# A change to a kernel

A Trainium2 kernel in raw Bass. Each change is traced through the code before it is run; then its result is given, and at the end why.

## The inputs

From the reference program:

~~~python
D_MODEL = 1024
BATCH = 1
SEQ = 512
DEPTH = 2
D_MIX = 1024
MLA_HEADS = 6
MLA_Q_RANK = 256
MLA_KV_RANK = 128
MLA_NOPE = 64
MLA_ROPE = 32
MLA_V = 64
ROPE_THETA = 10000.0
POOL_WINDOWS = (2, 4, 8, 16)
POOL_GROUP = 64
POOL_WIDTH = POOL_GROUP * len(POOL_WINDOWS)
FOX_HEADS = 6
FOX_HEAD_DIM = 64
FOX_GATE_BIAS_INIT = 2.0
BLOCK_Q = 128
D_FF = 2816
EPS = 1e-6
IN_Q_A = MLA_Q_RANK
IN_KV_A = MLA_KV_RANK
IN_K_ROPE = MLA_ROPE
IN_POOL = POOL_WIDTH
IN_FOX_QKV = 3 * FOX_HEADS * FOX_HEAD_DIM
IN_FOX_F = FOX_HEADS
N_IN = IN_Q_A + IN_KV_A + IN_K_ROPE + IN_POOL + IN_FOX_QKV + IN_FOX_F
DEPTH_2 = 1
HEAD_DIM = 64
ATTN_WIDTH = 3 * D_MODEL // 8
ATTN_HEADS = ATTN_WIDTH // HEAD_DIM
ATTN_GROUPS = ((128, 1), (512, 4), (2048, 16))
ATTN_HEADS_PER_GROUP = ATTN_HEADS // len(ATTN_GROUPS)
RWKV_WIDTH = 3 * D_MODEL // 8
RWKV_HEADS = RWKV_WIDTH // HEAD_DIM
DECAY_LORA = 64
AAA_LORA = 64
GATE_LORA = 128
RWKV_IN = 3 * RWKV_WIDTH + DECAY_LORA + AAA_LORA + GATE_LORA
def setup_inputs(seed=0):
    out = dict(first_inputs(seed))
    for name, value in second_inputs(seed + 1).items():
        if name != "x":
            out[name + "_2"] = value
    return out
def setup_inputs(seed=0):
    import zlib
    import numpy as np
    out = dict(_drawn_inputs(seed))
    spreads = {}
    factors = {'q_a_norm': 7.133, 'kv_a_norm': 4.736}
    for name, (base, spread) in spreads.items():
        noise = np.random.default_rng([zlib.crc32(name.encode()), seed]).standard_normal(out[name].shape)
        drawn = base * np.exp(spread * noise) if base else spread * noise
        out[name] = jnp.asarray(drawn.astype(out[name].dtype))
    for name, factor in factors.items():
        out[name] = (out[name] * factor).astype(out[name].dtype)
    return out
~~~

## The kernel

This version passes the check below. Parts that the changes do not touch are left out, as marked.

~~~python
from contextlib import ExitStack
import concourse.bass as bass
from concourse import mybir
ALU = mybir.AluOpType
ACT = mybir.ActivationFunctionType
AX = mybir.AxisListType
F32 = mybir.dt.float32
BF16 = mybir.dt.bfloat16
F32R = mybir.dt.float32r
P = 128
S = 512
D = 1024
KD = D // P
FF = 2816
NJ = FF // P
HALF = D // 2
LAYERS = 2
EPS = 1e-6
NT = S // P
QR, KVR, ROPE, NOPE = 256, 128, 32, 64
HEADS = 6
HD = 64
MLA_SCALE = (NOPE + ROPE) ** -0.5
# ... lines 24 to 30 stand in the diff
C_W = 2308
M_QB, M_KV, M_PW = 0, 1536, 2304
M_W = 2560
G_N1, G_NM, G_N2, G_QA, G_KVA, G_PS, G_FB, G_FIN = 0, 8, 16, 24, 26, 27, 29, 30
# ... lines 35 to 38 left out
B2_ITEMS = 24
UNITS2 = 6 * NT
W2_WA, W2_G, W2_GV, W2_GG, W2_C, W2_B = 0, 384, 768, 1280, 1792, 2048
(H_NM, H_NF, H_FIN, H_MIX, H_W0, H_A0, H_KK, H_KA, H_RK, H_LW, H_LB, H_AR, H_AI, H_LS, H_D) = (
    0, 8, 16, 24, 35, 38, 41, 44, 47, 50, 53, 56, 64, 72, 80)
# ... lines 44 to 53 left out
def done(steps, name, t, p):
# ... lines 55 to 57 left out
PI_LO = TWO_PI - PI_HI
ROUND = 12582912.0
# ... lines 60 to 65 stand in the diff
        self.eng, self.sem, self.base, self.steps, self.k = eng, sem, base, steps, 0
    def __call__(self, ins):
        self.k += 1
        ins.then_inc(self.sem, 1)
        self.eng.wait_ge(self.sem, self.base + self.k)
    def end(self):
        assert self.k == self.steps, (self.k, self.steps)
def used(n):
    return n + 3
def build(nc, t_in, out):
    with ExitStack() as ctx:
        def sb(name, shape, dt=F32):
            return ctx.enter_context(nc.sbuf_tensor(name, shape, dt))
        def sem(name):
# ... lines 80 to 96 stand in the diff
        cstb = sb("cstb", [P, 4, P], BF16)
        scr = sb("scr", [P, 6720])
        tmp = scr[:, 0:6 * S].rearrange("p (a c) -> p a c", a=6)
# ... lines 100 to 104 left out
        ones = cst[:, C_ONE:C_ONE + P]
        cos = cst[:, C_COS:C_COS + S]
        sin = cst[:, C_SIN:C_SIN + S]
        eps = cst[:, C_EPS:C_EPS + 1]
        h_hi = highs[:, 0:8, :]
# ... lines 110 to 115 stand in the diff
        pt = [d2[:, 14 + 4 * b:18 + 4 * b, :] for b in range(2)]
# ... lines 117 to 120 left out
        ring_in = [sem("ring_in0"), sem("ring_in1")]
# ... lines 122 to 125 left out
        ring_free = sem("ring_free")
        wdr_free = sem("wdr_free")
        sq_ready = sem("sq_ready")
# ... lines 129 to 132 left out
        h_ready = sem("h_ready")
        x_upd = sem("x_upd")
        h_high = sem("h_high")
        h_split = sem("h_split")
        ring_high = sem("ring_high")
        ring_split = sem("ring_split")
        wd_high = sem("wd_high")
        wd_split = sem("wd_split")
# ... lines 141 to 146 stand in the diff
        down_ready = sem("down_ready")
        p_kv = sem("p_kv")
# ... lines 149 to 151 left out
        p_foxv = sem("p_foxv")
# ... lines 153 to 163 left out
        pool_out = sem("pool_out")
# ... lines 165 to 184 left out
        y_put = sem("y_put")
        wout_ready = sem("wout_ready")
# ... lines 187 to 260 left out
        g2s = sb("g2s", [P, G2_W])
        dvec = sb("dvec", [P, 3, 8])
        dstat = sb("dstat", [P, 3, 24])
        core = [d2[:, 14:22, :].rearrange("p a b -> p (a b)")[:, 0:3328], scr[:, 0:3328], scr[:, 3328:6656]]
        zst = d2[:, 14:22, :].rearrange("p a b -> p (a b)")[:, 3328:4096].rearrange("p (q s c) -> p q s c", q=3, s=4)
        R = {n: i for i, n in enumerate(
            ("N", "E1", "E2", "Nt", "Mak", "Mrb", "Mrk", "N2", "N2t", "Ya", "Yb", "N4", "N4t"))}
# ... lines 268 to 280 left out
        wgu, wd1, wd2, wmix, wsmall = t_in["wgu"], t_in["wd1"], t_in["wd2"], t_in["wmix"], t_in["wsmall"]
        block = ctx.enter_context(nc.Block())
        def mm(o, w, r, start, stop):
            return nc.tensor.matmul(o, w, r, start=start, stop=stop, skip_group_check=True)
        @block.sync
        def _(sp):
            sp.dma_start(x[:, :, :], t_in["x"]).then_inc(x_in, 16)
            def gu_item(f, j, s, n):
                sp.wait_ge(ring_free, n + 1)
                sp.dma_start(ring[:, s, 0:2 * KD * P], wgu[f, j]).then_inc(ring_in[s], 16)
            def wd_item(f, j, s, n):
                sp.wait_ge(wdr_free, n + 1)
                sp.dma_start(wdr[:, s, :], wd1[f, j]).then_inc(wdr_in[s], 16)
            def swiglu(f, n0):
                with sp.Fori(0, NJ // 2) as jj:
                    for s in range(2):
                        gu_item(f, 2 * jj + s, s, n0 + 2 * jj + s)
                        wd_item(f, 2 * jj + s, s, f * NJ + 2 * jj + s)
                for i in range(6):
                    sp.wait_ge(ring_free, n0 + NJ + i + 1)
# ... lines 301 to 308 stand in the diff
                swiglu(2 * l + 1, l * LAYER_ITEMS + FFN_ITEMS + MIX_ITEMS)
            base = LAYERS * LAYER_ITEMS
            last = ["xg", "v0", "v1", "v2", "aq2", "ak2", "av2", "su1"]
            for i in range(8):
                if i < 2:
                    sp.wait_ge(ring_free, base + i + 1)
                else:
                    sp.wait_ge(made, NUM[last[i - 2]] + 1)
                sp.dma_start(ring[:, i % 2, :], t_in["wmix2"][i]).then_inc(ring_in[i % 2], 16)
            for i in range(12):
                if i < 2:
                    sp.wait_ge(made, NUM[last[6 + i]] + 1)
                else:
                    sp.wait_ge(branch_mm, 2 * (i - 2) + 2)
                sp.dma_start(ring[:, i % 2, :], t_in["wmix2"][8 + i]).then_inc(ring_in[i % 2], 16)
            for i in range(4):
                if i < 2:
                    sp.wait_ge(branch_mm, 2 * (10 + i) + 2)
                else:
                    sp.wait_ge(out2_ready, 2 * (i - 2) + 2)
                sp.dma_start(ring[:, i % 2, :], t_in["wmix2"][20 + i]).then_inc(ring_in[i % 2], 16)
            sp.wait_ge(out2_ready, KD)
            swiglu(2 * LAYERS, base)
            sp.wait_ge(x_upd, 88)
            sp.dma_start(out, x[:, :, :]).then_inc(out_done, 16)
            sp.wait_ge(out_done, 16)
        @block.tensor
        def _(pe):
            pe.sem_inc(ring_free, 2)
            pe.sem_inc(wdr_free, 2)
            pe.wait_ge(cst_in, 16)
            pe.wait_ge(cstb_in, 16)
            def norm(n):
                for k in range(KD):
                    pe.wait_ge(sq_ready, 8 * n + k + 1)
                    last = mm(psum[:, 4, :], ones, h[:, k, :], k == 0, k == KD - 1)
                last.then_inc(sumsq_ready, 1)
            def mm3(o, w, r, start, stop):
# ... lines 347 to 358 stand in the diff
                    last.then_inc(ring_free if g else gate_ready, 1)
            def down1(j, s, f, start, stop):
                pe.wait_ge(wd_split, f * NJ + j + 1)
                pe.wait_ge(hid_split, 2 * f * NJ + j + 1)
                for m in range(4):
                    c = slice(m * P, (m + 1) * P)
                    last = mm3(psum[:, 4 + m, :], (wd_hi[:, s, c], wdr_lo[:, s, c]),
                               (hid_hi[:, s, :], hid_lo[:, s, :]), start, stop)
                    if m == 3:
# ... lines 368 to 388 stand in the diff
                        last = mm3(psum[:, m, :], (gu_hi[:, i % 2, c], ring_lo[:, i % 2, c]),
                                   (hid_hi[:, k % 2, :], hid_lo[:, k % 2, :]), k == 0, k == NJ - 1)
                        if m == 3:
                            last.then_inc(ring_free if k % 4 == 3 or k == NJ - 1 else hid_used, 1)
                        elif k == NJ - 1:
# ... lines 394 to 407 stand in the diff
                w = item(1, 256)
                project(3, w, 0, 128, p_qa)
                project(4, w, 128, 128, ring_free)
# ... lines 411 to 414 left out
                mm(psum[:, 5, :], ones, tmp[:, 0, :], True, True).then_inc(lat_ss, 1)
                pe.wait_ge(lat_sq, 3 * l + 3)
                mm(psum[:, 6, :], ones, tmp[:, 1, :], True, False)
                mm(psum[:, 6, :], ones, tmp[:, 2, :], False, True).then_inc(lat_ss, 1)
                for p in range(3):
# ... lines 420 to 424 left out
                    if p == 2:
                        pe.wait_ge(foxq_put, 6 * l + 2)
# ... lines 427 to 439 stand in the diff
                pe.wait_ge(foxk_put, 6 * l + 4)
# ... lines 441 to 485 left out
                def attend(a):
# ... lines 487 to 493 stand in the diff
                                  vt[a // HEADS][:, t, c:c + HD], pt[a % 2][:, t, t * P:S], t == 0, t == NT - 1)
# ... lines 495 to 504 left out
                for t in range(2):
                    for g in range(2):
                        r = slice(HD * g, HD * g + HD)
                        last = mm(psum[r, 7, :] if t else psum[r, 0, :], mixw[r, M_PW + HD * t:M_PW + HD * t + HD],
# ... lines 509 to 531 stand in the diff
            pe.wait_ge(mixw2_in, 32)
            hn = 24 * LAYERS
            for k in range(KD):
                pe.wait_ge(h_ready, hn + k + 1)
            def ring_item(i, cols):
                pe.wait_ge(ring_in[i % 2], (base // 2 + i // 2 + 1) * 16)
# ... lines 538 to 548 left out
            def head_sum(name, src, ready, value):
                pe.wait_ge(ready, value)
# ... lines 551 to 559 left out
            lo, hi = slice(0, 64), slice(64, 128)
# ... lines 561 to 787 left out
            def merge(branch, m):
                q = branch * KD + m
                item, half = 8 + q // 2, q % 2
# ... lines 791 to 845 left out
            for m in range(KD):
                item = 20 + m // 2
                if m % 2 == 0:
                    pe.wait_ge(ring_in[item % 2], (base // 2 + item // 2 + 1) * 16)
                if m == 0:
                    pe.wait_ge(merged_put, 3 * KD)
                w = ring[:, item % 2, (m % 2) * D:(m % 2 + 1) * D].rearrange("p (k c) -> p k c", k=KD)
                for k in range(KD):
# ... lines 854 to 860 stand in the diff
            act.dma_start(cst[:, :], t_in["cst"]).then_inc(cst_in, 16)
            act.dma_start(gains[:, :, :], t_in["gains"]).then_inc(gains_in, 16)
            act.dma_start(g2s[:, :], t_in["g2s"]).then_inc(gains_in, 16)
            act.wait_ge(cst_in, 16)
            act.wait_ge(gains_in, 32)
            act.wait_ge(x_in, 16)
            def norm(n, early=None):
                for k in range(KD):
                    act.wait_ge(x_upd, 8 * n + k + 1)
                    nc.scalar.activation(h[:, k, :], x[:, k, :], ACT.Square).then_inc(sq_ready, 1)
                if early is not None:
# ... lines 872 to 882 stand in the diff
            def swiglu(f, n0, free0):
                with act.Fori(0, NJ // 2) as jj:
                    for s in range(2):
                        j = 2 * jj + s
                        act.wait_ge(ring_in[1 - s], n0 * 8 + 16 * jj + 16 + 16 * s)
                        nc.scalar.activation(gu_hi[:, 1 - s, 0:2 * KD * P], ring[:, 1 - s, 0:2 * KD * P], ACT.Copy)\
                            .then_inc(ring_high, 1)
                        act.wait_ge(wdr_in[s], 16 * (f * (NJ // 2) + jj + 1))
                        nc.scalar.activation(wd_hi[:, s, :], wdr[:, s, :], ACT.Copy).then_inc(wd_high, 1)
                        act.wait_ge(gate_ready, f * NJ + j + 1)
                        nc.scalar.activation(probs[:, s, :], psum[:, s, :], ACT.Silu).then_inc(silu_ready, 1)
                        act.wait_ge(wdr_free, f * NJ + j + 1)
                        act.wait_ge(hid_ready, f * NJ + j + 1)
                        nc.scalar.activation(hid_hi[:, s, :], hid[:, j, :], ACT.Copy).then_inc(hid_high, 1)
                for k in range(NJ):
                    if k < 2:
                        act.wait_ge(wdr_free, used(f * NJ + NJ - 2 + k))
                    elif (k - 2) % 4 == 3:
                        act.wait_ge(ring_free, used(free0 + NJ + (k - 2) // 4))
                    else:
                        act.wait_ge(hid_used, f * (NJ - 6) + (k - 2) - (k - 2) // 4 + 1)
                    nc.scalar.activation(hid_hi[:, k % 2, :], hid[:, k, :], ACT.Copy).then_inc(hid_high, 1)
                    if k in NEXT_ITEM:
                        i = NEXT_ITEM[k]
                        split_ring(NJ + i, i % 2, n0, DOWN_COLS[i])
# ... lines 908 to 917 stand in the diff
                for t in range(2):
                    if t:
                        act.wait_ge(ring_free, used(n0 + 2))
# ... lines 921 to 926 stand in the diff
                nc.scalar.activation(tmp[:, 1, :], psum[:, 6, :], ACT.Sqrt, bias=eps, scale=1.0 / QR).then_inc(lat_rms, 1)
                g = slice(64, 70)
                act.wait_ge(fz_ready, l + 1)
                nc.scalar.activation(wdr[g, 0, :], probs[g, 1, :], ACT.Exp, scale=-1.0).then_inc(astep, 1)
# ... lines 931 to 945 stand in the diff
                    nc.scalar.activation(hid[0:NOPE, a, :], psum[0:NOPE, (7, 0)[a % 2], :], ACT.Copy,
                                         scale=MLA_SCALE).then_inc(mlaqn_put, 1)
                for t in range(NT):
                    act.wait_ge(p_mlav, 4 * l + t + 1)
                    nc.scalar.activation(vt[0][:, t, :], psum[:, (4, 1, 2, 3)[t], 0:384], ACT.Copy).then_inc(mlav_put, 1)
                def put_turned(u):
# ... lines 952 to 955 left out
                    nc.scalar.activation(pt[a % 2][:, 0:i + 1, i * P:(i + 1) * P],
                                         psum[:, 3 + u % 2, 0:(i + 1) * P].rearrange("p (t c) -> p t c", t=i + 1),
# ... lines 958 to 964 stand in the diff
                        n = (u % NT + 1) * P
# ... lines 966 to 970 left out
                    if u >= 2:
# ... lines 972 to 990 stand in the diff
            act.dma_start(mixw[:, :], t_in["wsmall2"]).then_inc(mixw2_in, 16)
            act.dma_start(c2, t_in["cst2"]).then_inc(mixw2_in, 16)
            def read_out(name, out_, in_, func=ACT.Copy, **kw):
                act.wait_ge(made, NUM[name] + 1)
                nc.scalar.activation(out_, in_, func, **kw).then_inc(read, 1)
            def bank(name):
# ... lines 997 to 1003 left out
            def prep(p):
# ... lines 1005 to 1011 left out
                nc.scalar.activation(tmp[:, 1, :], tmp[:, 0, :], ACT.Square).then_inc(kk_sq, 1)
# ... lines 1013 to 1083 left out
            for t in range(NT):
                for name in ACT_STEPS:
                    for p in range(3):
# ... lines 1087 to 1092 left out
                        act.wait_ge(rw_mm, done(MM_STEPS, src[0], t, p))
                        nc.scalar.activation(src[1], src[2], ACT.Copy).then_inc(rw_act, 1)
            for p in range(3):
                act.wait_ge(gn_in, p + 1)
                nc.scalar.activation(tmp[:, 3 + p, :], tmp[:, p, :], ACT.Square).then_inc(gn_act, 1)
# ... lines 1098 to 1106 left out
            for m in range(2):
                act.wait_ge(s_gl, m + 1)
                nc.scalar.activation(hid[:, 14 + m, :], hid[:, 12 + m, :], ACT.Square).then_inc(s_gla, 1)
# ... lines 1110 to 1113 left out
                act.wait_ge(glu_mm, 3 + m)
                nc.scalar.activation(hid[:, 16 + m, :], psum[:, 2 + m, :], ACT.Sigmoid).then_inc(glu_act, 1)
# ... lines 1116 to 1122 stand in the diff
        def _(dve):
            nc.vector.memset(upad[:, :, :], 0.0).then_inc(pads_zero, 1)
# ... lines 1125 to 1130 left out
            def norm(n, gain, into, split=None):
                dve.wait_ge(rms_ready, n + 1)
                nc.vector.reciprocal(tmp[:, 1, :], tmp[:, 0, :]).then_inc(rstd_ready, 1)
                dve.wait_ge(rstd_ready, n + 1)
                for k in range(KD):
                    nc.vector.scalar_tensor_tensor(out=into[:, k, :], in0=x[:, k, :], scalar=gain[:, k:k + 1],
                                                   in1=tmp[:, 1, :], op0=ALU.mult, op1=ALU.mult)\
                        .then_inc(h_ready if into is h else x_upd, 1)
                    if split is not None and k:
                        split(k - 1)
                if split is not None:
                    split(KD - 1)
            def residual(order, scale):
                for m, bank, ready, value in order:
                    dve.wait_ge(ready, value)
                    nc.vector.scalar_tensor_tensor(out=x[:, m, :], in0=psum[:, bank, :], scalar=scale, in1=x[:, m, :],
# ... lines 1147 to 1166 stand in the diff
                        dve.wait_ge(silu_ready, f * NJ + j + 1)
                        dve.wait_ge(ring_free, used(n0 + j))
                        nc.vector.tensor_tensor(hid[:, j, :], probs[:, s, :], psum[:, 2 + s, :], ALU.mult)\
                            .then_inc(hid_ready, 1)
                        dve.wait_ge(hid_high, 2 * f * NJ + j + 1)
                        low(hid_lo[:, s, :], hid[:, j, :], hid_hi[:, s, :].bitcast(F32), hid_split)
                for k in range(NJ):
                    dve.wait_ge(hid_high, (2 * f + 1) * NJ + k + 1)
# ... lines 1175 to 1181 stand in the diff
                         + [(4 + m, m, down_ready, 6 * f + m + 4) for m in range(3)]
                         + [(7, 3, ring_free, used(n0 + FFN_ITEMS - 1))], scale)
# ... lines 1184 to 1189 stand in the diff
                nc.vector.tensor_tensor(probs[64:96, 0, :], probs[0:32, 0, :], probs[0:32, 2, :], ALU.add).then_inc(kr_done, 1)
                g = slice(64, 70)
                step(nc.vector.tensor_scalar(probs[g, 2, :], psum[g, 2, :], gains[g, l, G_FB:G_FB + 1], None, ALU.add))
# ... lines 1193 to 1198 stand in the diff
                                               in1=tmp[:, 0, :], op0=ALU.mult, op1=ALU.mult).then_inc(lat_n, 1)
# ... lines 1200 to 1206 left out
                step(nc.vector.tensor_tensor(probs[g, 2, :], probs[g, 2, :], wdr[g, 1, :], ALU.subtract))
# ... lines 1208 to 1217 stand in the diff
                    b = a % 2
# ... lines 1219 to 1235 left out
                def normalise(u):
                    n = (u % NT + 1) * P
                    dve.wait_ge(expd, UNITS * l + u + 1)
                    nc.vector.reciprocal(stat[:, u % 3, 2:3], stat[:, u % 3, 1:2]).then_inc(rsum, 1)
# ... lines 1240 to 1259 stand in the diff
            base = LAYERS * LAYER_ITEMS
# ... lines 1261 to 1264 left out
            def mix(name, o):
# ... lines 1266 to 1270 left out
                STT(out=o, in0=o, scalar=g2s[:, c:c + 1], in1=z, op0=ALU.mult, op1=ALU.add).then_inc(mixed, 1)
# ... lines 1272 to 1363 left out
            def powers(tab, n_max):
                n = 1
                while n < n_max:
                    c0, s0 = tab[:, 0, :, 1:n + 1], tab[:, 1, :, 1:n + 1]
# ... lines 1368 to 1549 left out
            for q in range(2 * KD, 3 * KD):
# ... lines 1551 to 1557 stand in the diff
        def _(pool):
            pool.dma_start(cstb[:, :, :], t_in["cstb"]).then_inc(cstb_in, 16)
            pool.wait_ge(cst_in, 16)
            with pool.Fori(0, LAYERS) as l:
# ... lines 1562 to 1581 left out
                lo, hi = slice(0, 64), slice(64, 128)
# ... lines 1583 to 1634 left out
def pack_inputs(a):
# ... lines 1636 to 1639 left out
    def tiles(w):
        return w.reshape(-1, P, w.shape[1]).transpose(1, 0, 2)
    gus, d1s, d2s = [], [], []
    def ffn(gu, down):
# ... lines 1644 to 1649 left out
        d2s.append(second.reshape(6, 4, P, HALF).transpose(0, 2, 1, 3).reshape(6, P, 4 * HALF))
    for l in range(LAYERS):
        ffn(a["ffn1_w_gu"][l], a["ffn1_w_down"][l])
# ... lines 1653 to 1659 stand in the diff
        w = a["w_in"][l]
        kr = w[:, 384:416]
        fox = w[:, 672:1824]
# ... lines 1663 to 1673 stand in the diff
        wkv = a["w_kv_b"][l].reshape(KVR, HEADS, 2, 64)
        small[l, :, M_KV:M_KV + 768] = wkv.transpose(0, 2, 1, 3).reshape(KVR, -1)
        small[l, :, M_PW:M_PW + 128] = a["pool_w"][l].reshape(2, P, 64).transpose(1, 0, 2).reshape(P, -1)
# ... lines 1677 to 1711 left out
    items = [lora]
# ... lines 1713 to 1731 left out
    for i, n in enumerate(("re", "im")):
# ... lines 1733 to 1735 left out
        for g in range(16):
            r = 16 * (g % 8)
            c0 = W2_B + (g // 8 * 2 + i) * P + 64 * (g % 2)
# ... lines 1739 to 1749 left out
    low = j < i
# ... lines 1751 to 1760 left out
def kernel(**inputs):
# ... lines 1762 to 1766 left out
    t_in = {k: nc.dram_tensor("in_" + k, v.shape, mybir.dt.from_np(v.dtype), kind="ExternalInput").ap()
# ... lines 1768 to 1773 left out
~~~

## The check

Each version is built for the chip and then run in the instruction-level simulator with its race detector on. The run must end, and the outputs must be finite and agree with the reference within bounds. A version can fail by a data race, a semaphore race, a deadlock, NaN or inf, wrong values, a read of memory that it has not written, or a refusal by the build. The simulator fills memory that was never written with NaN and refuses most reads of bytes that still belong to an earlier tile. The race detector takes semaphore waits and drains, with what follows from them, as order. Queue order serves between TensorE's matmuls and transposes, except in the row-tile case below; on another engine it does not order a compute instruction's write after an earlier compute instruction's read, whatever the distance. It also counts as data races, when nothing orders them, two engines on one PSUM bank and 32-partition quadrant, reads included; two matmuls from different row tiles of one tiling mode into one bank and quadrant; and two Pool instructions in which different Q7 cores both read or both write the same 16 partitions, the cores being counted from each operand's start partition. A wait on an engine's compute instruction covers its earlier compute instructions. Most reads of SBUF or PSUM bytes last written under another tensor's name are refused, padding included.

## Change 1, to the kernel above

~~~diff
--- before.py
+++ after.py
@@ -24,7 +24,9 @@
 FOX_SCALE = HD ** -0.5
 UNITS = 2 * HEADS * NT
 SLOT = 8 * 384
-MIX_ITEMS = 10
+MIX_COLS = [198, 256, 256, 256, 256, 256, 256, 128]
+MIX_OUT = 4
+MIX_ITEMS = len(MIX_COLS) + MIX_OUT
 FFN_ITEMS = NJ + 6
 LAYER_ITEMS = 2 * FFN_ITEMS + MIX_ITEMS
 C_ID, C_ONE, C_COS, C_SIN, C_RC, C_EPS = 0, 128, 256, 768, 1280, 2304
@@ -60,6 +62,7 @@
 GELU_C = 0.7978845608028654
 W_STEPS = 283
 DOWN_COLS = [4 * HALF] * 5 + [2 * HALF]
+OUT_SPLIT = {30: 8, 34: 9}
 NEXT_ITEM = {1: 1, 7: 2, 11: 3, 15: 4, 19: 5}
 class Chain:
     def __init__(self, eng, sem, base, steps):
@@ -80,17 +83,18 @@
             return ctx.enter_context(nc.semaphore(name))
         psum = ctx.enter_context(nc.psum_tensor("psum", [P, 8, 512], F32))
         x = sb("x", [P, KD, S])
-        hid = sb("hid", [P, 24, S])
         with ExitStack() as whole:
-            h, ring, wdr, d2 = (whole.enter_context(nc.sbuf_tensor(n, shape, F32)) for n, shape in (
+            h, ring, wdr, d2, hid = (whole.enter_context(nc.sbuf_tensor(n, shape, F32)) for n, shape in (
                 ("h", [P, KD, S]),
                 ("ring", [P, 2, SLOT]),
                 ("wdr", [P, 2, HALF]),
-                ("d2", [P, 22, S])))
+                ("d2", [P, 22, S]),
+                ("hid", [P, 24, S])))
         h_lo = sb("h_lo", [P, KD, S], F32R)
         ring_lo = sb("ring_lo", [P, 2, SLOT], F32R)
         wdr_lo = sb("wdr_lo", [P, 2, HALF], F32R)
         highs = sb("highs", [P, 22, S], F32R)
+        hid_r = sb("hid_r", [P, 24, S], F32R)
         mixw = sb("mixw", [P, M_W])
         gains = sb("gains", [P, LAYERS, G_W])
         cst = sb("cst", [P, C_W])
@@ -110,6 +114,9 @@
         gu_hi = highs[:, 8:16, :].rearrange("p a b -> p (a b)").rearrange("p (s c) -> p s c", s=2)
         hid_hi, hid_lo = highs[:, 16:18, :], highs[:, 18:20, :]
         wd_hi = highs[:, 20:22, :]
+        mix_hi = [highs[:, 14 + 4 * b:18 + 4 * b, :].rearrange("p a b -> p (a b)") for b in range(2)]
+        out_hi = [hid_r[:, 12 * b:12 * b + 4, :].rearrange("p a b -> p (a b)") for b in range(2)]
+        y_hi, y_lo = h_lo, highs[:, 0:8, :]
         y = d2[:, 0:8, :]
         vt = [d2[:, 8 + 3 * b:11 + 3 * b, :].rearrange("p a b -> p (a b)").rearrange(
             "p (t c) -> p t c", t=NT) for b in range(2)]
@@ -141,6 +148,7 @@
         hid_high = sem("hid_high")
         hid_split = sem("hid_split")
         hid_used = sem("hid_used")
+        y_split = sem("y_split")
         gate_ready = sem("gate_ready")
         silu_ready = sem("silu_ready")
         hid_ready = sem("hid_ready")
@@ -301,8 +309,9 @@
                     sp.dma_start(ring[:, i % 2, 0:DOWN_COLS[i]], wd2[f, i][:, 0:DOWN_COLS[i]]).then_inc(ring_in[i % 2], 16)
             def mixer(l, n0):
                 for i in range(MIX_ITEMS):
+                    c = 2 * D if i >= len(MIX_COLS) else KD * MIX_COLS[i]
                     sp.wait_ge(ring_free, n0 + i + 1)
-                    sp.dma_start(ring[:, i % 2, :], wmix[l, i]).then_inc(ring_in[i % 2], 16)
+                    sp.dma_start(ring[:, i % 2, 0:c], wmix[l, i][:, 0:c]).then_inc(ring_in[i % 2], 16)
             with sp.Fori(0, LAYERS) as l:
                 swiglu(2 * l, l * LAYER_ITEMS)
                 mixer(l, l * LAYER_ITEMS + FFN_ITEMS)
@@ -347,12 +356,12 @@
                 mm(o, w[0], r[0], start, False)
                 mm(o, w[0], r[1], False, False)
                 return mm(o, w[1], r[0], False, stop)
-            def gate_up(j, s, f, first=False):
-                pe.wait_ge(ring_split, f * FFN_ITEMS + j + 1)
+            def gate_up(j, s, n0, first=None):
+                pe.wait_ge(ring_split, n0 + j + 1)
                 for g in range(2):
                     for k in range(KD):
-                        if first and g == 0:
-                            pe.wait_ge(h_split, KD * f + k + 1)
+                        if first is not None and g == 0:
+                            pe.wait_ge(h_split, first + k + 1)
                         c = slice((g * KD + k) * P, (g * KD + k + 1) * P)
                         last = mm3(psum[:, 2 * g + s, :], (gu_hi[:, s, c], ring_lo[:, s, c]),
                                    (h_hi[:, k, :], h_lo[:, k, :]), k == 0, k == KD - 1)
@@ -368,21 +377,21 @@
                         last.then_inc(wdr_free, 1)
                     elif stop:
                         last.then_inc(down_ready, 1)
-            def swiglu(f):
-                gate_up(0, 0, f, first=True)
-                gate_up(1, 1, f)
+            def swiglu(f, n0, h0):
+                gate_up(0, 0, n0, first=h0)
+                gate_up(1, 1, n0)
                 down1(0, 0, f, True, False)
                 with pe.Fori(1, NJ // 2) as jj:
                     for s in range(2):
                         j = 2 * jj + s
                         pe.wait_ge(hid_ready, f * NJ + j - 1)
-                        gate_up(j, s, f)
+                        gate_up(j, s, n0)
                         down1(j - 1, 1 - s, f, False, False)
                 down1(NJ - 1, 1, f, False, True)
                 for k in range(NJ):
                     i = k // 4
                     if k % 4 == 0:
-                        pe.wait_ge(ring_split, f * FFN_ITEMS + NJ + i + 1)
+                        pe.wait_ge(ring_split, n0 + NJ + i + 1)
                     pe.wait_ge(hid_split, (2 * f + 1) * NJ + k + 1)
                     for m in range(4):
                         c = slice((k % 4) * HALF + m * P, (k % 4) * HALF + (m + 1) * P)
@@ -394,14 +403,16 @@
                             last.then_inc(down_ready, 1)
             def mixer(l, n0):
                 def item(i, cols):
-                    pe.wait_ge(ring_in[i % 2], n0 * 8 + 8 * (i - i % 2) + 16)
-                    return ring[:, i % 2, 0:KD * cols].rearrange("p (k c) -> p k c", k=KD)
+                    pe.wait_ge(ring_split, n0 + i + 1)
+                    return [w[:, 0:KD * cols].rearrange("p (k c) -> p k c", k=KD)
+                            for w in (mix_hi[i % 2], ring_lo[:, i % 2, :])]
                 def project(bank, w, c0, m, done):
                     for k in range(KD):
-                        last = mm(psum[0:m, bank, :], w[:, k, c0:c0 + m], h[:, k, :], k == 0, k == KD - 1)
+                        if done is p_kv:
+                            pe.wait_ge(h_split, 24 * l + 8 + k + 1)
+                        last = mm3(psum[0:m, bank, :], (w[0][:, k, c0:c0 + m], w[1][:, k, c0:c0 + m]),
+                                   (h_hi[:, k, :], h_lo[:, k, :]), k == 0, k == KD - 1)
                     last.then_inc(done, 1)
-                for k in range(KD):
-                    pe.wait_ge(h_ready, 24 * l + 8 + k + 1)
                 w = item(0, 198)
                 project(1, w, 0, 128, p_kv)
                 project(2, w, 128, 70, ring_free)
@@ -427,13 +438,20 @@
                         pe.wait_ge(foxk_put, 6 * l + 2)
                     project((7, 5, 7)[p], w, 0, 128, p_foxqk)
                     project((0, 6, 0)[p], w, 128, 128, ring_free)
-                w = item(6, 384)
                 pe.wait_ge(lat_n, 3 * l + 3)
                 pe.wait_ge(cum_ready, l + 1)
-                for t in range(NT):
-                    for k in range(KD):
-                        last = mm(psum[:, 1 + t, 0:384], h[:, k, t * P:(t + 1) * P], w[:, k, :], k == 0, k == KD - 1)
-                    last.then_inc(p_foxv if t < NT - 1 else ring_free, 1)
+                for i, c0 in ((6, 0), (7, 256)):
+                    n = MIX_COLS[i]
+                    w = item(i, n)
+                    for t in range(NT):
+                        c = slice(t * P, (t + 1) * P)
+                        for k in range(KD):
+                            last = mm3(psum[:, 1 + t, c0:c0 + n], (h_hi[:, k, c], h_lo[:, k, c]),
+                                       (w[0][:, k, :], w[1][:, k, :]), k == 0, k == KD - 1)
+                        if t == NT - 1:
+                            last.then_inc(ring_free, 1)
+                        elif i == 7:
+                            last.then_inc(p_foxv, 1)
                 pe.wait_ge(mixw_in, 16 * l + 16)
                 wq = mixw[:, M_QB:M_QB + 1536].rearrange("p (k c) -> p k c", k=2)
                 pe.wait_ge(foxq_put, 6 * l + 4)
@@ -487,7 +505,7 @@
                     pair = a // 2
                     pe.wait_ge(pt_put, UNITS * l + 4 * a + 4)
                     if pair >= 2:
-                        pe.wait_ge(y_put, 6 * l + pair - 1)
+                        pe.wait_ge(y_split, 8 * l + pair - 1)
                     c = HD * (a % HEADS)
                     for t in range(NT):
                         last = mm(psum[HD * (a % 2):HD * (a % 2) + HD, 5 + pair % 2, t * P:S],
@@ -509,23 +527,23 @@
                                   tmp[r, 4 * t, :], True, True)
                     last.then_inc(p_pooly, 1)
                 for m in range(KD):
-                    i = 7 + m // 3
-                    if m % 3 == 0:
-                        pe.wait_ge(ring_in[i % 2], n0 * 8 + 8 * (i - i % 2) + 16)
+                    i = len(MIX_COLS) + m // 2
+                    if m % 2 == 0:
+                        pe.wait_ge(ring_split, n0 + i + 1)
                     if m == 0:
-                        pe.wait_ge(y_put, 6 * l + 6)
-                        pe.wait_ge(pool_out, 2 * l + 2)
-                    w = ring[:, i % 2, (m % 3) * D:(m % 3 + 1) * D].rearrange("p (k c) -> p k c", k=KD)
+                        pe.wait_ge(y_split, 8 * l + 8)
                     for k in range(KD):
-                        last = mm(psum[:, (m + 4) % 8, :], w[:, k, :], y[:, k, :], k == 0, k == KD - 1)
-                    last.then_inc(ring_free if m in (2, 5, 7) else wout_ready, 1)
+                        c = slice((m % 2) * D + k * P, (m % 2) * D + (k + 1) * P)
+                        last = mm3(psum[:, (m + 4) % 8, :], (out_hi[i % 2][:, c], ring_lo[:, i % 2, c]),
+                                   (y_hi[:, k, :], y_lo[:, k, :]), k == 0, k == KD - 1)
+                    last.then_inc(ring_free if m % 2 else wout_ready, 1)
             with pe.Fori(0, LAYERS) as l:
                 norm(3 * l)
-                swiglu(2 * l)
+                swiglu(2 * l, l * LAYER_ITEMS, 24 * l)
                 norm(3 * l + 1)
                 mixer(l, l * LAYER_ITEMS + FFN_ITEMS)
                 norm(3 * l + 2)
-                swiglu(2 * l + 1)
+                swiglu(2 * l + 1, l * LAYER_ITEMS + FFN_ITEMS + MIX_ITEMS, 24 * l + 16)
             norm(3 * LAYERS)
             base = LAYERS * LAYER_ITEMS
             norm(3 * LAYERS + 1)
@@ -854,7 +872,7 @@
                     last = mm(psum[:, (m + 4) % 8, :], w[:, k, :], merged[:, k, :], k == 0, k == KD - 1)
                 last.then_inc(out2_ready, 1)
             norm(3 * LAYERS + 2)
-            swiglu(2 * LAYERS)
+            swiglu(2 * LAYERS, base, 24 * LAYERS)
             norm(3 * LAYERS + 3)
         @block.scalar
         def _(act):
@@ -872,11 +890,12 @@
                     early()
                 act.wait_ge(sumsq_ready, n + 1)
                 nc.scalar.activation(tmp[:, 0, :], psum[:, 4, :], ACT.Sqrt, bias=eps, scale=1.0 / D).then_inc(rms_ready, 1)
-            def split_ring(i, s, n, cols=2 * KD * P):
+            def split_ring(i, s, n, cols=2 * KD * P, into=None):
                 act.wait_ge(ring_in[s], n * 8 + 8 * (i - s) + 16)
-                nc.scalar.activation(gu_hi[:, s, 0:cols], ring[:, s, 0:cols], ACT.Copy).then_inc(ring_high, 1)
-            def norm_split(n, f, n0, h0):
-                norm(n, (lambda: split_ring(0, 0, n0)))
+                into = gu_hi[:, s, :] if into is None else into[s]
+                nc.scalar.activation(into[:, 0:cols], ring[:, s, 0:cols], ACT.Copy).then_inc(ring_high, 1)
+            def norm_split(n, early, h0):
+                norm(n, early)
                 for k in range(KD):
                     act.wait_ge(h_ready, h0 + k + 1)
                     nc.scalar.activation(h_hi[:, k, :], h[:, k, :], ACT.Copy).then_inc(h_high, 1)
@@ -908,10 +927,14 @@
             def mixer(l):
                 n0 = l * LAYER_ITEMS + FFN_ITEMS
                 act.dma_start(mixw[:, :], wsmall[l]).then_inc(mixw_in, 16)
+                def split(i):
+                    split_ring(i, i % 2, n0, KD * MIX_COLS[i], mix_hi)
+                split(1)
                 act.wait_ge(p_kv, l + 1)
                 nc.scalar.activation(tmp[:, 0, :], psum[:, 1, :], ACT.Square).then_inc(lat_sq, 1)
                 act.wait_ge(p_qa, l + 1)
                 nc.scalar.activation(tmp[:, 1, :], psum[:, 3, :], ACT.Square).then_inc(lat_sq, 1)
+                split(2)
                 act.wait_ge(ring_free, used(n0 + 1))
                 nc.scalar.activation(tmp[:, 2, :], psum[:, 4, :], ACT.Square).then_inc(lat_sq, 1)
                 act.wait_ge(pads_zero, 2)
@@ -921,6 +944,8 @@
                     else:
                         act.wait_ge(p_pool, l + 1)
                     nc.scalar.activation(upad[:, t, 16:], psum[:, (7, 0)[t], :], ACT.Copy).then_inc(pool_in, 1)
+                    if t == 0:
+                        split(3)
                 act.wait_ge(lat_ss, 2 * l + 1)
                 nc.scalar.activation(tmp[:, 0, :], psum[:, 5, :], ACT.Sqrt, bias=eps, scale=1.0 / KVR).then_inc(lat_rms, 1)
                 act.wait_ge(lat_ss, 2 * l + 2)
@@ -931,15 +956,17 @@
                 act.wait_ge(astep, l + 1)
                 nc.scalar.activation(wdr[g, 1, :], wdr[g, 0, :], ACT.Ln, bias=1.0).then_inc(fe_ready, 1)
                 for p in range(3):
+                    split(4 + p)
                     act.wait_ge(p_foxqk, 3 * l + p + 1)
                     for e in range(2):
                         nc.scalar.activation(hid[0:HD, 6 + 2 * p + e, :], psum[HD * e:HD * e + HD, (7, 5, 7)[p], :],
                                              ACT.Copy, scale=FOX_SCALE).then_inc(foxq_put, 1)
+                split(7)
                 for t in range(NT):
                     if t < NT - 1:
                         act.wait_ge(p_foxv, 3 * l + t + 1)
                     else:
-                        act.wait_ge(ring_free, used(n0 + 6))
+                        act.wait_ge(ring_free, used(n0 + 7))
                     nc.scalar.activation(vt[1][:, t, :], psum[:, 1 + t, 0:384], ACT.Copy).then_inc(foxv_put, 1)
                 for a in range(HEADS):
                     act.wait_ge(p_mlaq, 6 * l + a + 1)
@@ -958,7 +985,7 @@
                                          ACT.Copy).then_inc(pt_put, 1)
                 def put_y(pair):
                     act.wait_ge(yh_ready, 12 * l + 2 * pair + 2)
-                    nc.scalar.activation(y[:, pair if pair < 3 else pair + 2, :], psum[:, 5 + pair % 2, :],
+                    nc.scalar.activation(y_hi[:, pair if pair < 3 else pair + 2, :], psum[:, 5 + pair % 2, :],
                                          ACT.Copy).then_inc(y_put, 1)
                 for u in range(UNITS + 2):
                     if u < UNITS:
@@ -972,19 +999,25 @@
                         put_turned(u - 2)
                     if u >= 12 and (u - 12) % 8 == 0:
                         put_y((u - 12) // 8)
+                    if u in OUT_SPLIT:
+                        split_ring(OUT_SPLIT[u], OUT_SPLIT[u] % 2, n0, 2 * D, out_hi)
                 put_y(5)
                 for t in range(2):
                     act.wait_ge(p_pooly, 2 * l + t + 1)
-                    nc.scalar.activation(y[:, 3 + t, :], psum[:, (0, 7)[t], :], ACT.Copy,
+                    nc.scalar.activation(y_hi[:, 3 + t, :], psum[:, (0, 7)[t], :], ACT.Copy,
                                          scale=gains[:, l, G_PS + t:G_PS + t + 1]).then_inc(pool_out, 1)
+                for i in (10, 11):
+                    split_ring(i, i % 2, n0, 2 * D, out_hi)
             with act.Fori(0, LAYERS) as l:
                 n0 = l * LAYER_ITEMS
-                norm_split(3 * l, 2 * l, n0, 24 * l)
+                norm_split(3 * l, lambda: split_ring(0, 0, n0), 24 * l)
                 swiglu(2 * l, n0, n0)
-                norm(3 * l + 1)
+                n1 = l * LAYER_ITEMS + FFN_ITEMS
+                norm_split(3 * l + 1, lambda: split_ring(0, 0, n1, KD * MIX_COLS[0], mix_hi), 24 * l + 8)
                 mixer(l)
-                n0 = l * LAYER_ITEMS + FFN_ITEMS + MIX_ITEMS
-                norm_split(3 * l + 2, 2 * l + 1, n0, 24 * l + 16)
+                n2 = l * LAYER_ITEMS + FFN_ITEMS + MIX_ITEMS
+                norm_split(3 * l + 2, lambda: split_ring(0, 0, n2), 24 * l + 16)
+                n0 = n2
                 swiglu(2 * l + 1, n0, n0)
             norm(3 * LAYERS)
             norm(3 * LAYERS + 1)
@@ -1116,7 +1149,7 @@
             for q in range(2 * KD, 3 * KD):
                 gate(q)
             base = LAYERS * LAYER_ITEMS
-            norm_split(3 * LAYERS + 2, 2 * LAYERS, base + B2_ITEMS, 24 * LAYERS + 8)
+            norm_split(3 * LAYERS + 2, lambda: split_ring(0, 0, base + B2_ITEMS), 24 * LAYERS + 8)
             swiglu(2 * LAYERS, base + B2_ITEMS, base)
             norm(3 * LAYERS + 3)
         @block.vector
@@ -1147,20 +1180,21 @@
                                                    op0=ALU.mult, op1=ALU.add).then_inc(x_upd, 1)
             def low(out_, whole, hi, made):
                 return nc.vector.tensor_tensor(out_, whole, hi, ALU.subtract).then_inc(made, 1)
-            def low_ring(s, cols=2 * KD * P):
-                low(ring_lo[:, s, 0:cols], ring[:, s, 0:cols], gu_hi[:, s, 0:cols].bitcast(F32), ring_split)
-            def norm_split(n, f, gain):
-                dve.wait_ge(ring_high, f * FFN_ITEMS + 1)
-                low_ring(0)
+            def low_ring(s, cols=2 * KD * P, hi=None):
+                hi = gu_hi[:, s, 0:cols] if hi is None else hi[s][:, 0:cols]
+                low(ring_lo[:, s, 0:cols], ring[:, s, 0:cols], hi.bitcast(F32), ring_split)
+            def norm_split(n, n0, h0, gain, cols=2 * KD * P, hi=None):
+                dve.wait_ge(ring_high, n0 + 1)
+                low_ring(0, cols, hi)
                 def split(k):
-                    dve.wait_ge(h_high, KD * f + k + 1)
+                    dve.wait_ge(h_high, h0 + k + 1)
                     low(h_lo[:, k, :], h[:, k, :], h_hi[:, k, :].bitcast(F32), h_split)
                 norm(n, gain, h, split)
             def swiglu(f, n0, scale=0.5):
                 with dve.Fori(0, NJ // 2) as jj:
                     for s in range(2):
                         j = 2 * jj + s
-                        dve.wait_ge(ring_high, f * FFN_ITEMS + j + 2)
+                        dve.wait_ge(ring_high, n0 + j + 2)
                         low_ring(1 - s)
                         dve.wait_ge(wd_high, f * NJ + j + 1)
                         low(wdr_lo[:, s, :], wdr[:, s, :], wd_hi[:, s, :].bitcast(F32), wd_split)
@@ -1175,7 +1209,7 @@
                     low(hid_lo[:, k % 2, :], hid[:, k, :], hid_hi[:, k % 2, :].bitcast(F32), hid_split)
                     if k in NEXT_ITEM:
                         i = NEXT_ITEM[k]
-                        dve.wait_ge(ring_high, f * FFN_ITEMS + NJ + i + 1)
+                        dve.wait_ge(ring_high, n0 + NJ + i + 1)
                         low_ring(i % 2, DOWN_COLS[i])
                 residual([(m, 4 + m, down_ready, 6 * f + m + 1) for m in range(3)]
                          + [(3, 7, wdr_free, used((f + 1) * NJ - 1))]
@@ -1184,6 +1218,10 @@
             def mixer(l):
                 n0 = l * LAYER_ITEMS + FFN_ITEMS
                 step = Chain(dve, vstep, VSTEPS * l, VSTEPS)
+                def split(i):
+                    dve.wait_ge(ring_high, n0 + i + 1)
+                    low_ring(i % 2, KD * MIX_COLS[i], mix_hi)
+                split(1)
                 dve.wait_ge(ring_free, used(n0))
                 step(nc.vector.tensor_tensor(probs[0:32, 0, :], psum[0:32, 2, :], cos[0:32, :], ALU.mult))
                 step(nc.vector.tensor_tensor(probs[0:32, 2, :], psum[32:64, 2, :], sin[32:64, :], ALU.mult))
@@ -1193,6 +1231,8 @@
                 nc.vector.scalar_tensor_tensor(out=probs[g, 1, :], in0=probs[g, 2, :], scalar=-1.0, in1=probs[g, 2, :],
                                                op0=ALU.mult, op1=ALU.max).then_inc(fz_ready, 1)
                 step(nc.vector.tensor_scalar(probs[g, 2, :], probs[g, 2, :], 0.0, None, ALU.min))
+                split(2)
+                split(3)
                 dve.wait_ge(lat_rms, 2 * l + 1)
                 step(nc.vector.reciprocal(tmp[:, 0, :], tmp[:, 0, :]))
                 nc.vector.scalar_tensor_tensor(out=tmp[:, 5, :], in0=psum[:, 1, :], scalar=gains[:, l, G_KVA:G_KVA + 1],
@@ -1208,10 +1248,12 @@
                 step(nc.vector.tensor_tensor_scan(probs[g, 1, :], ones[g, 0:1].to_broadcast([6, S]), probs[g, 2, :], 0.0, ALU.mult, ALU.add))
                 nc.vector.tensor_scalar(probs[g, 2, :], probs[g, 1, :], -1.0, None, ALU.mult).then_inc(cum_ready, 1)
                 for p in range(3):
+                    split(4 + p)
                     dve.wait_ge(ring_free, used(n0 + 3 + p))
                     for e in range(2):
                         nc.vector.tensor_copy(hid[0:HD, 18 + 2 * p + e, :], psum[HD * e:HD * e + HD, (0, 6, 0)[p], :])\
                             .then_inc(foxk_put, 1)
+                split(7)
                 for a in range(HEADS):
                     dve.wait_ge(p_sw, 2 * l + a // 3 + 1)
                     r = slice(32 * (a % 3), 32 * (a % 3) + 32)
@@ -1240,20 +1282,43 @@
                     dve.wait_ge(rsum, UNITS * l + u + 1)
                     nc.vector.tensor_scalar(probs[:, u % 3, 0:n], probs[:, u % 3, 0:n], stat[:, u % 3, 2:3], None, ALU.mult)\
                         .then_inc(normd, 1)
+                def low_y(pair):
+                    dve.wait_ge(y_put, 6 * l + pair + 1)
+                    m = pair if pair < 3 else pair + 2
+                    low(y_lo[:, m, :], psum[:, 5 + pair % 2, :], y_hi[:, m, :].bitcast(F32), y_split)
                 for u in range(UNITS + 1):
                     if u < UNITS:
                         negmax(u)
                     if u >= 1:
                         normalise(u - 1)
-                residual([(m, (m + 4) % 8, ring_free, used(n0 + 7 + m // 3)) if m in (2, 5, 7)
-                          else (m, (m + 4) % 8, wout_ready, 5 * l + (1, 2, 0, 3, 4, 0, 5)[m]) for m in range(KD)], 1.0)
+                    if u >= 13 and (u - 13) % 8 == 0:
+                        low_y((u - 13) // 8)
+                    if u - 1 in OUT_SPLIT:
+                        i = OUT_SPLIT[u - 1]
+                        dve.wait_ge(ring_high, n0 + i + 1)
+                        low_ring(i % 2, 2 * D, out_hi)
+                low_y(5)
+                for t in range(2):
+                    dve.wait_ge(pool_out, 2 * l + t + 1)
+                    nc.vector.scalar_tensor_tensor(out=y_lo[:, 3 + t, :], in0=psum[:, (0, 7)[t], :],
+                                                   scalar=gains[:, l, G_PS + t:G_PS + t + 1],
+                                                   in1=y_hi[:, 3 + t, :].bitcast(F32), op0=ALU.mult, op1=ALU.subtract)\
+                        .then_inc(y_split, 1)
+                for m in range(KD):
+                    if m in (2, 4):
+                        j = len(MIX_COLS) + 1 + m // 2
+                        dve.wait_ge(ring_high, n0 + j + 1)
+                        low_ring(j % 2, 2 * D, out_hi)
+                    ready, value = (ring_free, used(n0 + len(MIX_COLS) + m // 2)) if m % 2 else (wout_ready, 4 * l + m // 2 + 1)
+                    residual([(m, (m + 4) % 8, ready, value)], 1.0)
                 step.end()
             with dve.Fori(0, LAYERS) as l:
-                norm_split(3 * l, 2 * l, gains[:, l, G_N1:G_N1 + 8])
+                norm_split(3 * l, l * LAYER_ITEMS, 24 * l, gains[:, l, G_N1:G_N1 + 8])
                 swiglu(2 * l, l * LAYER_ITEMS)
-                norm(3 * l + 1, gains[:, l, G_NM:G_NM + 8], h)
+                norm_split(3 * l + 1, l * LAYER_ITEMS + FFN_ITEMS, 24 * l + 8, gains[:, l, G_NM:G_NM + 8],
+                           KD * MIX_COLS[0], mix_hi)
                 mixer(l)
-                norm_split(3 * l + 2, 2 * l + 1, gains[:, l, G_N2:G_N2 + 8])
+                norm_split(3 * l + 2, l * LAYER_ITEMS + FFN_ITEMS + MIX_ITEMS, 24 * l + 16, gains[:, l, G_N2:G_N2 + 8])
                 swiglu(2 * l + 1, l * LAYER_ITEMS + FFN_ITEMS + MIX_ITEMS)
             norm(3 * LAYERS, gains[:, 0, G_FIN:G_FIN + 8], x)
             norm(3 * LAYERS + 1, g2s[:, H_NM:H_NM + 8], h)
@@ -1551,7 +1616,7 @@
                 merge(q)
             step.end()
             residual([(m, (m + 4) % 8, out2_ready, m + 1) for m in range(KD)], 1.0)
-            norm_split(3 * LAYERS + 2, 2 * LAYERS, g2s[:, H_NF:H_NF + 8])
+            norm_split(3 * LAYERS + 2, base, 24 * LAYERS, g2s[:, H_NF:H_NF + 8])
             swiglu(2 * LAYERS, base, 1.0)
             norm(3 * LAYERS + 3, g2s[:, H_FIN:H_FIN + 8], x)
         @block.gpsimd
@@ -1653,7 +1718,7 @@
         ffn(a["ffn2_w_gu"][l], a["ffn2_w_down"][l])
     ffn(a["ffn_w_gate_up_2"][0], a["ffn_w_down_2"][0])
     t["wgu"], t["wd1"], t["wd2"] = np.stack(gus), np.stack(d1s), np.stack(d2s)
-    mix = np.zeros((LAYERS, MIX_ITEMS, P, SLOT), f)
+    mix = np.zeros((LAYERS, MIX_ITEMS, P, 2 * D), f)
     small = np.zeros((LAYERS, P, M_W), f)
     gains = np.zeros((P, LAYERS, G_W), f)
     for l in range(LAYERS):
@@ -1663,11 +1728,11 @@
         items = [np.concatenate([w[:, 256:384], kr, kr[:, 16:], kr[:, :16], w[:, 1824:1830]], 1),
                  w[:, 0:256], w[:, 416:672]]
         items += [np.concatenate([fox[:, P * p:P * p + P], fox[:, 384 + P * p:384 + P * p + P]], 1) for p in range(3)]
-        items += [fox[:, 768:1152]]
+        items += [fox[:, 768:1024], fox[:, 1024:1152]]
         for i, it in enumerate(items):
             mix[l, i, :, :KD * it.shape[1]] = tiles(it).reshape(P, -1)
         for m in range(KD):
-            mix[l, 7 + m // 3, :, (m % 3) * D:(m % 3 + 1) * D] = tiles(a["w_out"][l][:, m * P:(m + 1) * P]).reshape(P, -1)
+            mix[l, 8 + m // 2, :, (m % 2) * D:(m % 2 + 1) * D] = tiles(a["w_out"][l][:, m * P:(m + 1) * P]).reshape(P, -1)
         wq = a["w_q_b"][l].reshape(QR, HEADS, NOPE + ROPE)
         sw = np.concatenate([wq[:, :, NOPE + ROPE // 2:], wq[:, :, NOPE:NOPE + ROPE // 2]], 2).reshape(QR, -1)
         small[l, :, M_QB:M_QB + 1536] = tiles(np.concatenate([wq.reshape(QR, -1), sw], 1)).reshape(P, -1)
~~~

### Trace

1. The hunks, in order.
- Constants: `MIX_COLS` (8 items), `MIX_OUT = 4`, so `MIX_ITEMS` goes from 10 to 12. `OUT_SPLIT = {30: 8, 34: 9}`.
- Buffers: `hid` moves into the `whole` stack and `hid_r` is added after `highs`. New views are `mix_hi` (highs rows 14-17, 18-21), `out_hi` (hid_r rows 0-3, 12-15), `y_hi = h_lo` and `y_lo` (highs rows 0-7). New semaphore `y_split`.
- SP mixer: loads only the columns used.
- PE: `gate_up` and `swiglu` count from `n0` and `h0`. The mixer uses `mm3`; fox V is split over items 6 and 7; `attend` waits on `y_split`; the output projection takes items 8-11, two m per item.
- ACT: `split_ring(into=)`, `norm_split(n, early, h0)`, splits 1-7 in the mixer, 8-9 through `OUT_SPLIT`, 10-11 at the end. `put_y` and the pool copies write `y_hi`.
- DVE: matching `low_ring` calls, `low_y`, pool lows, and the residual interleaved with `low_ring` of items 10 and 11.
- `pack_inputs`: new `mix` width 2*D and new item layout.

2. Where do the buffers lie? Inside `whole` come h (16 KiB per partition), ring (24), wdr (4), d2 (44) and hid (48). The stack closes, and h_lo, ring_lo, wdr_lo, highs and hid_r follow with the same sizes in the same order. h_lo, ring_lo and wdr_lo are therefore in place over their wholes, and highs lies over d2, hid_r over hid. Separate placement would need 2 x 136 = 272 KiB, against 224 KiB active per partition in the Trainium skill's SBUF page. The aliasing is thus the design, and no space is added.

3. Ring counts. `LAYER_ITEMS` is 2*28+12 = 68, and `n0` for the mixer is 28 in layer 0. SP waits `ring_free >= n0+i+1`; with the initial 2, item i waits until item i-2 is freed. Every `n0` is even, so `n*8 + 8*(i-s) + 16` gives 240 for items 0 and 1 in layer 0: 15 loads of that slot. PE frees each of items 0-7 once (for 6 and 7 at t == 3) and 8-11 at odd m, making 12. `h_split` per layer is 24, with offsets 0, 8 and 16. The final swiglu has `ring_split` base 136 and `h0` 48, which match because block 2 makes no splits. These counts close.

4. mix_hi reuse. ACT `split(2)` writes mix_hi[0] after `ring_in[0]` for item 2. SP loads that only after item 0 is freed, so PE's reads of mix_hi[0] are ordered before it. Items 3-7 go the same way. Item 0 writes rows 14-17 over the old gu_hi and hid_hi after ACT has waited all eight `x_upd` values, the last of which follows the last down matmul. Closed.

5. Deadlock in the projections? ACT does split 1, waits p_kv and p_qa, then does split 2. PE's item 1 needs DVE `split(1)`, which DVE issues before its first mixer wait. Split 3 needs item 1 freed, and ACT has already waited `used(n0+2)`. `split(4+p)` needs item 2+p, which PE frees before it needs item 4+p. `split(7)` needs item 5. No cycle appears.

6. Fox V in banks 1-4: item 6 writes columns 0:256 and item 7 columns 256:384. The latter's start clears the has_written bits of the bank, not the data. Item 6's groups have finished, so its data stands. ACT reads bank 1+t only after item 7's t part (`p_foxv`) or `used(n0+7)`. Closed.

7. out_hi over hid rows 0-3 and 12-15. Row a holds the nope part of MLA query a; the key rows stand in lines left out. ACT writes at u = 30 and 34, long after the scores of units 0-15. `swiglu` rewrites hid rows 0-21 under the name `hid` before reading them. Item 10 overwrites out_hi[0] after item 8 is freed, item 11 overwrites out_hi[1] after item 9 is freed. No fault in the printed lines.

8. y planes. `put_y` writes y_hi from bank 5 or 6, `low_y` waits `y_put` and reads the same bank, so the two engines are ordered. PE's `attend` for pair 2 waits `y_split >= 8l+1` before it reuses bank 5. Per layer `y_split` rises by 6 + 2 = 8, and PE waits 8l+8 before m = 0. y_hi replaces h_lo after all projections are finished. Closed.

9. How long does y_hi live, and what writes those bytes next? PE reads `y_hi[:, k, :]`, k = 0..7, in every m from 0 to 7. y_hi is h_lo, which lies on h. The next user of h is ACT's `norm(3 * l + 2)`:
`act.wait_ge(x_upd, 8 * n + k + 1)` then `activation(h[:, k, :], x[:, k, :], ACT.Square)`.
DVE's `residual([(m, ...)])` increments `x_upd` once per m. Thus `x_upd >= 8n+1` proves only that output tile m = 0 is finished. Before this change y was d2 rows 0-7, and these squares did not touch it.

10. Does something else hold ACT back? Before that norm ACT runs `for i in (10, 11): split_ring(...)`. Item 11 arrives in ring slot 1 after SP's `ring_free >= n0+12`, that is, mixer items 0-9 freed. Item 9 is freed at m = 3. So ACT knows that m = 0..3 are finished and nothing of m = 4..7.

11. By hand in layer 0, n = 2. DVE does residuals 0 and 1, low_ring of item 10, residuals 2 and 3, then waits `ring_high` for item 11, runs low_ring, and waits for m = 4. `x_upd` values 17..20 exist by then. ACT finishes the copy of item 11, passes `x_upd >= 17` and writes h[:, 0, :]. PE is free to start m = 4 once item 10 is split, and it still has to read y_hi[:, 0, :] for m = 4, 5, 6 and 7. Its m = 6 needs `ring_split` of item 11, which itself follows ACT's split of that item. The only waits on ACT's side are ring_in and x_upd, and neither covers m = 7.

12. Could the `early` hook serve? It runs after the eight squares, so it comes too late. For k = 7 the wait covers m = 7, but k = 0..6 have no cover for the later m. PE waits on nothing that orders its m = 4..7 reads after the squares either. The write and the reads of the same SBUF bytes are unordered on every schedule.

13. Remaining places. y_lo in highs rows 0-7 is next written as h_hi in `norm_split`, after `h_ready`. That needs `rms_ready`, hence all eight squares and `x_upd` of m = 7, so it is ordered. out_hi rows are rewritten by swiglu after the same point. The low_ring of items 10 and 11 is in place after ring_high. `pack_inputs` places item 8 + m//2 at (m%2)*D, matching PE's slices.

14. Weighing. The one fault is ACT's Square into h[:, k, :] against PE's reads of y_hi[:, k, :] in the output projection. It is met first in layer 0, at the second norm_split after the mixer. If a square lands before a later matmul reads it, that matmul would also see bytes written under h, with wrong contents. However, m = 4 can start as soon as m = 3 ends, while item 11 is still being loaded and copied, so the unordered pair comes up first as an ACT write after earlier PE reads. The forecast is a data race, with a refused read across names as the lesser possibility.

Verdict before the run: it fails with a data race (chance of passing: 4 in 100).

### Result

The version failed with a data race.

~~~text
RaceCondition: Single-core race (core 0)
WRITE(h) without proper synchronization with prior op READ(h_lo) which is PE instruction #2497, but this WRITE is only synchronized with PE instructions through #2470.
Prior Instruction I-2568 :  PE Matmult out=[dt.float32@psum_set+512:[[4096, 128], [1, 512]]] in=[dt.float32r@h_lo_set:[[4096, 128], [1, 512]], dt.float32r@ring_lo_set+1024:[[6144, 128], [1, 128]]] start_tensor_calc=False stop_tensor_calc=False tile_size=(128, 128) tile_position=(0, 0) 
Current Instruction I-7254 : ACT Activation wait:S[x_upd]>=R[Activation_tmp_7251] out=[dt.float32@h_set:[[4096, 128], [1, 512]]] in=[dt.float32@x_set:[[4096, 128], [1, 512]], 0, 1, 0] func=ActivationFunctionType.Square  update:S[sq_ready]++1
~~~

## Trying a fix

Steps 9 to 11 found this. Bank 1 (`psum_set+512`) and `ring_lo_set+1024` make PE #2497 m = 5, k = 0, third `mm3` matmul; #2470, 27 earlier, ends m = 3. ACT's `Square` needs completion of m = 7, whose last matmul raises `ring_free`.

~~~diff
--- before.py
+++ after.py
@@ -1009,4 +1009,5 @@
                 for i in (10, 11):
                     split_ring(i, i % 2, n0, 2 * D, out_hi)
+                act.wait_ge(ring_free, used(n0 + MIX_ITEMS - 1))
             with act.Fori(0, LAYERS) as l:
                 n0 = l * LAYER_ITEMS
~~~

`used(n0 + 11)` is n0 + 14, which is 2 + n0 + 12, so only the release after m = 7 satisfies it, and all reads of `y_hi` precede the squares. ACT has copied items 10 and 11 by then, and neither PE nor DVE needs more from it, so no cycle arises. No bytes or increments are added. The main risk is a fault in layer 1 or the second block that this stop hid. Chance of passing: 85 in 100.

The patched version passed the check.

The pass confirms that `used(n0 + MIX_ITEMS - 1)` closes the race and that nothing the first stop hid, in layer 1 or the second block, fails the check; the patched version was not run on a chip. The patch cures the fault: `h[:, k, :]` is free only once m = 7 has read plane k. It gives up the overlap of the squares with m = 4 to 7.

## Why change 1 failed

The message reports a breach of this rule: a write over bytes that another engine reads must be ordered after the last read, and a matmul operand read again for every output tile is free only after the last tile has read it. Before the change `y` was `d2[:, 0:8, :]`, apart from `h`, so a wait per tile on `x_upd` was enough for the squares. A chip could be harmed: the Trainium skill's architecture page calls unsynced concurrent access to the same memory a real hazard, and later tiles could multiply squares in place of `y_hi`.

The trace in hindsight. The forecast was right, and steps 9 to 11 decided it. Step 5 is false where it says "ACT has already waited `used(n0+2)`" before split 3. That wait stands under `if t:` and comes after `split(3)`; the wait already passed is `used(n0 + 1)`, which does show item 1 freed, so the finding holds. That step's "before its first mixer wait" is loose as well: DVE's `split(1)` itself begins with a wait on `ring_high`, which ACT's split 1 meets. Step 14 is false in "at the second norm_split after the mixer": it is the first after the mixer and the third of the layer. Step 7 rested partly on left-out lines for the key rows; the patched version's pass bears out its finding. The failing run settled step 14's doubt: the pair was met as an ACT write after a PE read, not as a refused read across names.

To carry over. When a buffer is moved onto bytes that another name uses, find the next writer of those bytes and check that its waits, with what follows from them, cover the last reader; an early value of a per-tile count such as `x_upd` does not cover a matmul operand that every later tile reads again, while the value for the last tile does.
